# A change to a kernel

A Trainium2 kernel in Tile. Each change is traced through the code before it is run; then its result is given, and at the end why.

## The inputs

From the reference program:

~~~python
D_MODEL = 1024
BATCH = 1
SEQ = 128
DEPTH = 2
DEC_BATCH = 1
DEC_SEQ = 1024
PAST_LEN = 128
GRID_W = 64
HEAD_DIM = 64
A_HEADS = 8
A_KV_HEADS = 2
A_GROUP = A_HEADS // A_KV_HEADS
B_HEADS = 4
WINDOW = 128
BLOCK = 128
N_BAND = -(-WINDOW // BLOCK)
ROPE_BASE = 10000.0
ATT_SIZES = [A_HEADS * HEAD_DIM, A_KV_HEADS * HEAD_DIM, A_KV_HEADS * HEAD_DIM,
             B_HEADS * 2 * HEAD_DIM, B_HEADS * 2 * HEAD_DIM, B_HEADS * 2 * HEAD_DIM]
ATT_IN = sum(ATT_SIZES)
ATT_OUT = A_HEADS * HEAD_DIM + B_HEADS * 2 * HEAD_DIM
D_RNN = 1280
RNN_BLOCKS = 10
RNN_BW = D_RNN // RNN_BLOCKS
CONV_W = 4
CONV_LEFT = (CONV_W - 1) // 2
RGLRU_C = 8.0
D_FF = 4 * D_MODEL
N_ATT = (DEPTH + 1) // 2
N_REC = DEPTH // 2
EPS = 1e-6
SCALE = HEAD_DIM ** -0.5
NEG = -1e30
kernel_name = 'hybrid_diffusion_prefix_step'
F32 = jnp.float32
~~~

The reference program's inputs, by name, type and shape:

~~~text
x_prompt: float32 [1, 128, 1024]
x_sample: float32 [1, 1024, 1024]
cache_a_k: float32 [1, 1, 128, 2, 64]
cache_a_v: float32 [1, 1, 128, 2, 64]
cache_b_k: float32 [1, 1, 128, 4, 128]
cache_b_v: float32 [1, 1, 128, 4, 128]
state_fwd: float32 [1, 1, 1280]
state_bwd: float32 [1, 1, 1280]
c: float32 [1, 1024]
c_ctx: float32 [1024]
norm1: float32 [2, 1024]
norm2: float32 [2, 1024]
w_ada: float32 [2, 1024, 6144]
b_ada: float32 [2, 6144]
w_mlp1: float32 [2, 1024, 4096]
w_mlp2: float32 [2, 4096, 1024]
att_w_in: float32 [1, 1024, 2304]
att_w_out: float32 [1, 1024, 1024]
att_sink: float32 [1, 8]
att_lam_qk: float32 [1, 4, 64]
att_subln: float32 [1, 128]
rec_w_in: float32 [1, 1024, 2560]
rec_conv_w: float32 [1, 4, 1280]
rec_conv_b: float32 [1, 1280]
rec_w_a: float32 [1, 2, 10, 128, 128]
rec_b_a: float32 [1, 2, 1280]
rec_w_x: float32 [1, 2, 10, 128, 128]
rec_b_x: float32 [1, 2, 1280]
rec_lam: float32 [1, 2, 1280]
rec_w_out: float32 [1, 1280, 1024]
final_norm: float32 [1024]
~~~

## The kernel

This version passes the check below. Parts that the changes do not touch are left out, as marked.

~~~python
from contextlib import ExitStack
import concourse.bass as bass
import concourse.tile as tile
from concourse import mybir
from concourse._compat import with_exitstack
F32 = mybir.dt.float32
F16 = mybir.dt.float16
BF16 = mybir.dt.bfloat16
I32 = mybir.dt.int32
AF = mybir.ActivationFunctionType
ALU = mybir.AluOpType
AX = mybir.AxisListType.X
PSUM = bass.MemoryType.PSUM
DRAM = bass.MemoryType.DRAM
P = 128
D = 1024
KD = D // P
LAT = 1024
CTX = 128
NT = LAT + CTX
KW = NT + CTX
# ... lines 22 to 25 left out
NRB = 10
DRNN = NRB * P
# ... lines 28 to 39 left out
STB = 6
# ... lines 41 to 47 left out
class Net:
# ... lines 49 to 56 left out
        self.ps = pool("acc", 1, space=PSUM).tile([P, 4096], F32, tag="ps", name="ps")
        self.turn = self.aturn = self.sturn = 0
        self.loads = self.nc.sync
# ... lines 60 to 91 left out
        self.nc.vector.tensor_reduce(t, src, axis=AX, op=ALU.max, apply_absolute_value=True)
# ... lines 93 to 96 left out
        ps = self.bank(0)[:, o:]
# ... lines 98 to 111 left out
    def split(self, hi, lo, src, s=None, eng=None):
# ... lines 113 to 121 left out
    def stage_buffer(self, i=None):
        pool, n = self.stg
        i = self.sturn = (self.sturn + 1 if i is None else i) % n
        return pool.tile([P, self.wsize], F32, tag=f"st{i}", name=f"st{i}")
    def stage(self, ap, kt, m, i=None):
        st = self.stage_buffer(i)
        v = st[:, :kt * m].rearrange("p (k m) -> p k m", k=kt)
        self.loads.dma_start(out=v, in_=ap)
# ... lines 130 to 165 left out
        ps = self.bank(0)
# ... lines 167 to 178 left out
        self.sc = self.ctile([P, KD, 32], "sc")
# ... lines 180 to 193 left out
        self.bada = (bt[:, 0:48], bt[:, 48:96])
        pn = self.rows_to_cols("pn", [tl(a["norm1"]), tl(a["norm2"])], rp, "pn")
        self.norm = {(1, 0): pn[:, 0:8], (1, 1): pn[:, 8:16], (2, 0): pn[:, 16:24], (2, 1): pn[:, 24:32]}
        self.mod = [self.ctile([P, 48, 2], f"mod{l}") for l in range(2)]
# ... lines 198 to 249 left out
    def norm_params(self, l, which):
# ... lines 251 to 257 left out
        A, B = AB[:, 0], AB[:, 1]
# ... lines 259 to 273 left out
    def norm_chunk(self, X, c, rst, A, B, tmp, pooled=POOLED):
# ... lines 275 to 308 left out
    def normed(self, X, rst, np_, tmp, keep=False):
        def after(c):
            if c == 0:
                self.h, self.u = self.new_h(0), {}
            self.h_chunk(self.h, c)
            A, B = (np_[0] if isinstance(np_, list) else np_)[:2]
            self.u[c] = self.norm_chunk(X, c, rst, A, B, tmp[c] if keep else tmp, () if keep else POOLED)
        return after
    def finish_chunk(self, X, sq, rst, c, m, tmp, i=None):
# ... lines 318 to 322 left out
        if i == 0:
            nc.scalar.activation(q, X[:, m, a:b], AF.Square)
        else:
            t = tmp()[:, :n]
            nc.scalar.activation(t, X[:, m, a:b], AF.Square)
            eng = nc.vector if i >= 6 and c != 1 else nc.gpsimd
            eng.tensor_tensor(q, q, t, op=ALU.add)
        if i == KD - 1:
            ps = self.bank()
            bl = BLKS[c]
            for i, blk in enumerate(bl):
# ... lines 334 to 338 left out
    def residual(self, X, plan, xin, sq, rst, tmp, ahead, after):
        nc = self.nc
        def evac(ps, m, gc, c):
            a, b = CH[c]
            s = STREAM[c]
            nc.vector.scalar_tensor_tensor(X[:, m, a:b], ps[:, a:b], gc[:, s:s + 1], xin(m)[:, a:b], op0=ALU.mult, op1=ALU.add)
        def evac_all(ps, m, gc):
            x = xin(m)
            for s, (a, b) in zip(STREAM, CH) if isinstance(x, Cols) else enumerate(SEG):
                nc.vector.scalar_tensor_tensor(X[:, m, a:b], ps[:, a:b], gc[:, s:s + 1], xin(m)[:, a:b], op0=ALU.mult, op1=ALU.add)
# ... lines 349 to 354 left out
        for n in range(full):
# ... lines 356 to 358 left out
            if n == AH:
                ahead()
# ... lines 361 to 363 left out
            for c in range(3):
                self.finish_chunk(X, sq, rst, c, m, tmp)
        tail = [ent(n) for n in range(full, len(plan))]
        pss = [self.acct() for _ in tail]
        for c in range(3):
            for ps, (m, ws, hs, gc) in zip(pss, tail):
                self.gemm(ps, ws, hs, chunks=CH[c:c + 1])
                evac(ps, m, gc, c)
                self.finish_chunk(X, sq, rst, c, m, tmp)
            if c:
                after(c - 1)
        after(2)
    def mlp_first(self, l):
        w = self.first = Quad(self, self.a["w_mlp1"][l][:, 0:256].rearrange("(k p) m -> p k m", p=P), True)
        w.load()
        w.at = self.sturn
# ... lines 380 to 386 stand in the diff
        A, B, z, gate = np_
        NP = DFF // 256
        y = self.sm.tile([P, NP, 5], F32, tag="my", name="my", bufs=1)
        Ws, gcs, G, F, BT = {}, {}, {}, {}, {}
        pp = self.bank(1)[:, :2 * P]
        ends = [0, 0, 0]
        def load(it):
            kind, i, c = it
            if kind == "U":
                w = Quad(self, w1[:, 256 * i:256 * i + 256].rearrange("(k p) m -> p k m", p=P), True)
            else:
                w = Quad(self, w2[512 * i:512 * i + 512, 512 * c:512 * c + 512].rearrange("(k p) m -> p k m", p=P), False)
            Ws[it] = w
            w.load(seq.index(it) + 1 + first)
        def bits(it):
            kind, i, c = it
            w = Ws[it]
            if it != seq[0]:
# ... lines 405 to 414 left out
        def product(ps, ws, hs, first=True, last=True):
            n = len(ws)
            for k in range(n):
                for i, (a, b) in enumerate(((0, 0), (0, 1), (1, 0))):
                    nc.tensor.matmul(ps, ws[k][a], hs[k][b], start=first and k == 0 and i == 0, stop=last and k == n - 1 and i == 2,
                                     skip_group_check=not (first and last))
# ... lines 421 to 423 left out
        def block(w, j, H, tiles, out):
# ... lines 425 to 428 left out
            def p1():
                st["a"] = acc()
                product(st["a"], w.block(0, 0, 0, j), H["B11"], last=False)
                st["x"] = tiles("x")
                nc.scalar.activation(st["x"], st["a"], AF.Copy)
            def p2():
                product(st["a"], w.block(0, 0, 1, j), H["B21"], False)
                out(0, 0, st["a"])
            def prompt():
                for o in range(2):
                    product(pp[:, o * P:(o + 1) * P], w.block(0, o, 0, j) + w.block(0, o, 1, j), H["prompt"])
                out(None, 2, pp)
            def p6():
                st["b"] = acc()
                product(st["b"], w.block(1, 0, 0, j), H["T2"])
                st["y"] = add(tiles("y"), "b", "x")
            def p5():
                st["d"] = acc()
                product(st["d"], w.block(1, 1, 1, j), H["T1"])
# ... lines 448 to 480 left out
        def up(p):
            w = Ws["U", p, 0]
            f = F[p] = {}
            sc = y[:, p, 1:2]
# ... lines 485 to 529 left out
        def down(i, c):
            w, gc = Ws["D", i, c], gcs[i, c]
            pairs = G[2 * i], G[2 * i + 1]
            H = {n: [g[n] for g in pairs] for n in ("B11", "B21", "B22", "T1", "T2", "T3", "T4")}
            H["prompt"] = [g["prompt"][k] for k in range(2) for g in pairs]
            last = i == NP // 2 - 1
            def outs(j):
                def out(o, cc, t):
                    for o_ in range(2) if o is None else (o,):
                        m = 2 * j + o_
                        X_ = X[:, 4 * c + m, slice(*CH[cc])]
                        t_ = t[:, o_ * P:(o_ + 1) * P] if o is None else t
                        v.scalar_tensor_tensor(X_, t_, gc[:, m, STREAM[cc]:STREAM[cc] + 1], X_, op0=ALU.mult, op1=ALU.add)
                        if last:
                            finish(cc, 4 * c + m, ends[cc])
                            ends[cc] += 1
                return out
            def tiles(n, j=0):
                if n in ("22", "21"):
                    n = "t" if (n == "21") == (last and c == 1) else n
                return None if len(n) == 2 else R(("d" if j == 0 else "e") + n)
            if last and c:
                b = [block(w, j, H, lambda n, j=j: tiles(n, j), outs(j)) for j in range(2)]
                for j in range(2):
                    yield from (b[j][n] for n in ("1", "p", "2", "6", "7_", "4"))
                for n in ("5_", "3_"):
                    for j in range(2):
                        yield b[j][n]
                for cc in (0, 2, 1):
                    after(cc)
            else:
                for j in range(2):
                    b = block(w, j, H, tiles, outs(j))
                    yield from (b[n] for n in ORDER)
        def spread():
            h, u = self.h, self.u
            part = lambda k, c: tuple(t[:, slice(*CH[c])] for t in h[k])
            K4 = range(KD // 2)
# ... lines 568 to 570 left out
            BT["prompt"] = [part(k, 2) for k in range(KD)]
            dB = self.sm.tile([P, KD // 2], F32, tag="dB", name="dB", bufs=2)
# ... lines 573 to 575 left out
            for k in K4:
# ... lines 577 to 579 left out
                for n, t, b in (("T2", u22, B[:, 4 + k, 0:1]), ("T1", u11, None), ("T3", u12, dB[:, k:k + 1]), ("T4", u21, None)):
                    if n == "T1":
                        r = self.hk.tile([P, 2, 512], F16, tag=f"hk{k}_1", name=f"hk{k}_1")
                        hi, lo = r[:, 0], r[:, 1]
                    else:
                        hi, lo = f16(f"{n}_{k}")
                    BT[n].append((hi, lo))
# ... lines 587 to 589 left out
                        nc.scalar.activation(hi, t, AF.Identity, bias=b)
                        v.scalar_tensor_tensor(lo, t, b, hi, op0=ALU.add, op1=ALU.subtract)
        seq = [("U", 0, 0), ("U", 1, 0)]
        for i in range(NP // 2):
            seq += ([("U", 2 * i + 2, 0)] if 2 * i + 2 < NP else []) + [("D", i, 0), ("D", i, 1)]
# ... lines 595 to 622 stand in the diff
                bits(seq[n + 2])
        for n, it in enumerate(seq):
            todo = pieces(n)
            kind, i, c = it
            if (kind, i) == ("D", NP // 2 - 1):
                ahead(c)
            for k, step in enumerate(up(i) if kind == "U" else down(i, c)):
                step()
                if kind == "U" or k % 2:
                    next(todo, None)
            for _ in todo:
# ... lines 634 to 639 left out
            elif c and 2 * i + 2 < NP:
                hidden(2 * i + 2)
    def attention_setup(self, es):
        nc, a, tc = self.nc, self.a, self.tc
        v = nc.vector
        one = self.one = es.enter_context(tc.tile_pool(name="a1", bufs=1))
        two = self.two = es.enter_context(tc.tile_pool(name="a2", bufs=2))
# ... lines 647 to 651 left out
        t = two.tile([P, KW], F32, tag="t", name="t", bufs=1)
        o = 0
        for i, n in enumerate(self.cap):
            w = self.cap[n].shape[1]
            nc.sync.dma_start(out=t[:, o:o + w], in_=self.cap[n])
            v.tensor_reduce(cm[:, i:i + 1], t[:, o:o + w], axis=AX, op=ALU.max, apply_absolute_value=True)
# ... lines 658 to 664 stand in the diff
        lz = one.tile([P, 8], F32, tag="lz", name="lz")
        lp = lamt[:, 4:6]
        v.tensor_tensor(lp, lamt[:, 0:4:2], lamt[:, 1:4:2], op=ALU.mult)
        v.tensor_reduce(lz[:, 0:2], lp, axis=AX, op=ALU.add)
        nc.scalar.activation(lz[:, 0:2], lz[:, 0:2], AF.Exp)
        v.tensor_tensor(lz[:, 2:3], lz[:, 0:1], lz[:, 1:2], op=ALU.subtract)
        v.tensor_scalar(lz[:, 2:3], lz[:, 2:3], LAM_INIT, None, op0=ALU.add)
        nc.scalar.activation(lz[:, 3:4], lz[:, 2:3], AF.Abs)
        v.tensor_scalar(lz[:, 3:4], lz[:, 3:4], float(NT), 1.0, op0=ALU.mult, op1=ALU.add)
        nc.scalar.activation(lz[:, 3:4], lz[:, 3:4], AF.Ln)
# ... lines 675 to 681 stand in the diff
        v.tensor_copy(self.mkb[:, 2], self.ident)
    def attention(self, np_, es):
        nc, a, tc = self.nc, self.a, self.tc
        v = nc.vector
        A, B, z, gate = np_
# ... lines 687 to 689 left out
        one, two = self.one, self.two
        late = es.enter_context(tc.tile_pool(name="a3", bufs=2))
        cos, sin = self.rope
        ln_c, neg_lam, sink, mkb, cap = self.ln_c, self.neg_lam, self.sink, self.mkb, self.cap
        tmp = lambda: two.tile([P, KW], F32, tag="t", name="t", bufs=1)
        def cached(n, c0, w):
            t = two.tile([P, P], F32, tag="ck", name="ck")
# ... lines 697 to 709 left out
        oD = self.dram.tile([8, P, 2, NT], F16, tag="oD", name="oD")
# ... lines 711 to 713 left out
        todo = [("ka", 0), ("qa", 0), ("va", 0)]
        for h in range(4):
            todo += [("kb", h), ("qb", h)] + ([("qa", h + 1)] if h < 3 else []) + [("vb", h)]
        chunks = self.two_chunks + [self.chunk(w_in, col[k] + P * h) for k, h in todo[2:]]
        def prep(i):
            ch = chunks[i]
            kind, h = todo[i]
# ... lines 721 to 739 left out
        def tail(i, ps):
            kind, h = todo[i]
            q = res["q", kind, h]
            c = P * h
            if kind[0] == "v":
                V = (one if kind == "va" else late).tile([P, 2, 10, P], F16, tag=kind, name=kind)
# ... lines 746 to 748 left out
                t = two.tile([P, P], F32, tag="vo", name="vo", bufs=1)
# ... lines 750 to 767 left out
            off, n = (CTX, KW) if key else (0, NT)
            t = tmp()
            nc.scalar.activation(t[:, off:off + NT], ps[:, :NT], AF.Copy, scale=q[:, 3:4])
            if key:
# ... lines 772 to 781 stand in the diff
                nc.gpsimd.tensor_tensor(l2, l2, t2, op=ALU.add)
                yield
            if key:
                pk = self.bank(0)[:, 2 * P:]
                nc.tensor.transpose(pk[:, 0:P], ckt, self.ident)
                nc.tensor.transpose(pk[:, P:2 * P], t[:, KW - CTX:KW], self.ident)
                nc.scalar.activation(t[:, 0:CTX], pk[:, 0:P], AF.Copy, scale=q[:, 0:1])
                o = two.tile([P, P], F32, tag="vo", name="vo", bufs=1)
# ... lines 790 to 796 stand in the diff
            yield
            r = []
            for x in range(2):
                rows = slice(64 * x, 64 * x + 64)
                T = (one if kind == "ka" else two if kind == "qa" else late).tile([P, 2 if key else 1, n], F16, tag=f"{kind}{x}", name=f"{kind}{x}")
                for p in range(2):
                    nc.sync.dma_start(out=T[64 * p:64 * p + 64, :, :], in_=H[rows, :, :n] if key else H[rows, p:p + 1, :n])
                r.append(T)
# ... lines 805 to 810 left out
        def finish(w):
            for _ in work[w]:
                pass
        def projections():
            for i in range(2):
                for _ in prep(i):
                    pass
            self.setup_rest()
            first = [self.acct(1), self.acct(0)]
            self.gemm_by_chunks(first, [[(chunks[i].v[0][:, k], chunks[i].v[1][:, k]) for k in range(KD)] for i in range(2)])
            chunks[2].load()
            work["prep"] = prep(2)
            for i, ps in enumerate(first):
                for _ in tail(i, ps):
                    next(work["prep"], None)
            for i, (kind, h) in list(enumerate(todo))[2:]:
                finish("prep")
                W = chunks[i]
                if i + 1 < len(chunks):
                    chunks[i + 1].load()
                    work["prep"] = prep(i + 1)
                ps = self.acct(1)
                for k in range(KD):
                    if kind[0] == "v":
                        for blk in ((0, 1), (2,), (3,), (4,), (5,), (6,), (7,), (8,))[k]:
                            for kk in range(KD):
                                for p, (x, y) in enumerate(((0, 0), (1, 0), (0, 1))):
                                    nc.tensor.matmul(ps[:, blk * P:(blk + 1) * P], self.h[kk][x][:, blk * P:(blk + 1) * P], W.v[y][:, kk, :],
                                                     start=kk == 0 and p == 0, stop=kk == KD - 1 and p == 2)
                    else:
                        self.mm(ps, (W.v[0][:, k], W.v[1][:, k]), self.h[k], CH, k == 0, k == KD - 1)
                    if k == KD - 1:
                        finish("tail")
# ... lines 844 to 846 left out
            finish("tail")
        def transposed(W, nb):
            WT = late.tile([P, 18, P], F16, tag="WT", name="WT", bufs=4)
            nc.sync.dma_start_transpose(out=WT[:, :nb, :], in_=W)
            return WT
        class Unit:
            def high(u):
                S = u.whole()
                n = S.shape[1]
                u.W = late.tile([P, 2 * NT], F16, tag="W", name="W")[:, :2 * n]
# ... lines 857 to 868 left out
            def last(u):
# ... lines 870 to 938 left out
        class UnitB(Unit):
# ... lines 940 to 953 left out
            def peak(u, x):
                if x == 0:
                    u.S = late.tile([P, 2 * NT], F32, tag="S", name="S")[:, :2 * u.nk].rearrange("p (x n) -> p x n", x=2)
                    u.st = late.tile([P, 10], F32, tag="stB", name="stB", bufs=5)
# ... lines 958 to 976 left out
            def out(u):
                nb, V = u.nb, res["vb", u.h]
                u.po = self.bank(0)[:, P:2 * P]
                for bi, vb in enumerate(u.vbl):
                    for p, (wv, vv) in enumerate(((0, 0), (1, 0), (0, 1))):
                        nc.tensor.matmul(u.po, u.WT[:, wv * nb + bi, :], V[:, vv, vb, :], start=bi == 0 and p == 0, stop=bi == nb - 1 and p == 2)
            def store(u):
                i = u.n % 2
                ot = u.otile()
                if i == 0:
                    res["ss"] = late.tile([P, 12], F32, tag="ss", name="ss")
                u.ss = res["ss"]
                nc.scalar.activation(ot, u.po, AF.Copy, scale=u.st[:, 8:9])
                jk = late.tile([P, P], BF16, tag="jk", name="jk", bufs=1)
# ... lines 991 to 1001 left out
        for _ in range(KD):
            next(pr)
            piece()
        finish("tail")
# ... lines 1006 to 1013 stand in the diff
            done[0] += 1
            return next(pr, 0) != 0
        def slices(t):
            lead = int(t // 9)
            part = min(1.0, (t - 9 * lead) / LEAD)
            target = 32 * lead + 32 * part if lead < 3 else 96 + 24 * part
            while done[0] < target and advance():
                pass
        def ensure(kind, h):
            while (kind, h) not in res:
                if work["tail"].gi_frame is None and not advance():
                    raise AssertionError
                next(work["tail"], None)
        def adas():
            if len(ada.loaded) < 2:
                ada.load()
            ada.step()
        live = set()
        def start(u):
            if u.kind == "B":
                ensure("kb", u.h)
                ensure("qb", u.h)
                u.scores(0)
# ... lines 1037 to 1051 left out
        def store(u):
            u.store()
            live.discard(u)
            if not live:
                while late_ends:
                    end(*late_ends.pop(0))
        def end(us):
            if live:
                late_ends.append((us,))
                return
            pt = self.bank(0)
            for i, u in enumerate(us):
# ... lines 1064 to 1067 left out
        for us, first, table in ((ua, -9, PLAN_A), (ub, 0, PLAN_B)):
            for i, u in enumerate(us):
# ... lines 1070 to 1073 left out
                if u.last():
# ... lines 1075 to 1080 left out
                for k, o in table:
                    t = max(t + 1e-4, first + i + o)
                    if k in fs:
                        events.append((t, fs[k]))
        for p in range(-9, 36 + 4):
            for o in PLAN_SLICE:
                events.append((p + o, lambda t=p + o: slices(t + 9)))
            for o in PLAN_TAIL:
                events.append((p + o, lambda: piece(("tail",))))
            for o in PLAN_PREP:
                events.append((p + o, lambda: piece(("prep",))))
            for o in PLAN_ADA:
                events.append((p + o, adas))
        for _, f in sorted(events, key=lambda e: e[0]):
            f()
        while ada.todo:
            ada.load()
            ada.step()
        while ada.step():
            pass
        inv_o = self.ctile(1, "inv_o")
        v.tensor_copy(inv_o, oq[:, 4:5])
        return oD, inv_o
    def recurrent(self, np_, tps, xD2):
        nc, a, tc = self.nc, self.a, self.tc
        v = nc.vector
        A, B, z, mod = np_[0]
# ... lines 1108 to 1117 left out
        def bits(kind, c):
            w = W[kind, c]
            w.bits()
            sc = taps[kind, c] = tps.tile([P, 16], F32, tag="taps", name="taps")
            v.tensor_tensor(sc[:, 8:9], invh, w.q[:, 1:2], op=ALU.mult)
            if kind == "x":
                cw, cb = self.conv_bound
                v.tensor_scalar(sc[:, 14:15], w.q[:, 2:3], z[:, 2:3], 32.0, op0=ALU.mult, op1=ALU.mult)
                v.tensor_scalar(sc[:, 14:15], sc[:, 14:15], cw, cb, op0=ALU.mult, op1=ALU.add)
                v.tensor_scalar(sc[:, 14:15], sc[:, 14:15], 1e-6, None, op0=ALU.max)
                self.pow2(sc[:, 11:13], sc[:, 14:15], 15)
                v.tensor_tensor(sc[:, 13:14], sc[:, 12:13], sc[:, 12:13], op=ALU.mult)
                v.tensor_tensor(sc[:, 8:9], sc[:, 8:9], sc[:, 11:12], op=ALU.mult)
                v.tensor_scalar(sc[:, 9:11], self.convb[:, 2 * c:2 * c + 2], sc[:, 11:12], None, op0=ALU.mult)
                v.tensor_scalar(sc[:, 0:8].rearrange("p (j n) -> p j n", j=4), self.convw[:, :, 2 * c:2 * c + 2], sc[:, 8:9], None, op0=ALU.mult)
        def whole(kind, c):
            w = W[kind, c] = win(kind, c)
            w.load()
# ... lines 1136 to 1139 left out
        def common(i, k0, k1):
            inv, cc = pk[:, NRB + 2 * i:NRB + 2 * i + 1], pk[:, NRB + 2 * i + 1:NRB + 2 * i + 2]
            two = lambda t: t.rearrange("p (c t) -> p c t", t=2)
            v.tensor_tensor(two(pk[:, k0:k1]), two(yq[:, k0:k1, 1]), rw[:, k0 // 2:k1 // 2, 1].unsqueeze(2).to_broadcast([P, (k1 - k0) // 2, 2]),
# ... lines 1144 to 1153 left out
        def part(m):
            hi = self.wp.tile([P, self.wsize], F16, tag="hi", name="hi")
            lo = self.wp.tile([P, self.wsize], F16, tag="lo", name="lo")
            st, _ = self.stage(w_out[:early * P, m * P:(m + 1) * P].rearrange("(k p) m -> p k m", p=P), early, P)
# ... lines 1158 to 1160 left out
        def part_split(w, i, stage):
            hi, lo, src = w
# ... lines 1163 to 1171 left out
        def cols(m):
            st, _ = self.stage(w_out[:, m * P:(m + 1) * P].rearrange("(k p) m -> p k m", p=P), NRB, P)
            src = st[:, :DRNN]
# ... lines 1175 to 1182 left out
        with ExitStack() as es:
            two = es.enter_context(tc.tile_pool(name="r2", bufs=2))
            late = []
            def conv_start(n, ps):
                sc = taps["x", n // 2]
                xx[n] = two.tile([P, NT], F32, tag="xx", name="xx")
                nc.scalar.activation(xx[n], ps[:, :NT], AF.Identity, scale=sc[:, 2 + n % 2:3 + n % 2], bias=sc[:, 9 + n % 2:10 + n % 2])
            def conv(n, ps, js):
                x, sc = xx[n], taps["x", n // 2]
# ... lines 1192 to 1264 left out
            def step(n, Tp):
# ... lines 1266 to 1273 left out
                def load():
                    if w:
                        w.load()
                    gate_weights(n + 1)
# ... lines 1278 to 1341 left out
                def rows():
                    t, _ = self.stage(w_out[(n - 1) * 256:n * 256, :].rearrange("(k p) m -> p k m", p=P), 2, D)
# ... lines 1344 to 1369 left out
            with tc.manual_schedule(engines={mybir.EngineType.Activation, mybir.EngineType.DVE, mybir.EngineType.PE}):
# ... lines 1371 to 1398 left out
                def first(m):
                    gc = self.sm.tile([P, 2], F32, tag="gco", name="gco", bufs=8)
                    v.tensor_scalar(gc, mod[:, m, :], first_inv[0], None, op0=ALU.mult)
# ... lines 1402 to 1405 left out
                first(0)
# ... lines 1407 to 1416 left out
                first(1)
            ps = self.bank()
            nc.tensor.transpose(ps[:2 * NRB, :P], fin.rearrange("p d n -> p (d n)"), self.ident)
            ft = two.tile([2 * NRB, P], F32, tag="ft", name="ft", bufs=1)
# ... lines 1421 to 1423 left out
        def entry(m):
            gc = self.sm.tile([P, 2], F32, tag="gco", name="gco", bufs=8)
            v.tensor_scalar(gc, mod[:, m, :], inv, None, op0=ALU.mult)
# ... lines 1427 to 1429 left out
        yield [lambda m=m: entry(m) for m in range(KD)], xk
    def run(self):
        nc, a, tc, ctx = self.nc, self.a, self.tc, self.ctx
        v = nc.vector
        xD = self.dram.tile([KD, P, NT], F32, tag="xD", name="xD")
# ... lines 1435 to 1438 left out
        with tc.tile_pool(name="rows", bufs=1, side="right") as rp:
            self.setup(rp)
            with ExitStack() as es, tc.tile_pool(name="xt", bufs=1, side="right") as xp, tc.tile_pool(name="xu", bufs=3, side="right") as tp:
                ada = Ada(self, [(0, 0)], 1, lambda: xp.tile([P, 1024], F32, tag="st", name="st", bufs=STB),
                          lambda: tp.tile([P, 512], F32, tag="u", name="u"))
                X = xp.tile([P, KD, NT], F32, tag="X", name="X")
                ss = self.ctile(9, "ss0")
                def block(blk):
                    xt = xp.tile([P, D], F32, tag="xt", name="xt", bufs=4)
                    src = a["x_prompt"][0] if blk == 8 else a["x_sample"][0, blk * P:(blk + 1) * P, :]
                    self.last_x = nc.sync.dma_start(out=xt, in_=src)
# ... lines 1450 to 1453 left out
                    for k in range(KD):
                        nc.tensor.transpose(ps[:, k * P:(k + 1) * P], xt[:, k * P:(k + 1) * P], self.ident)
                    dst = X[:, :, blk * P:(blk + 1) * P]
                    srcv = ps[:, :D].rearrange("p (k t) -> p k t", k=KD)
                    nc.scalar.activation(dst[:, 0:4], srcv[:, 0:4], AF.Copy)
                    v.tensor_copy(dst[:, 4:8], srcv[:, 4:8])
# ... lines 1460 to 1471 stand in the diff
                        for ch in self.two_chunks:
                            ch.load(st=xp.tile([P, 1024], F32, tag="stw", name="stw", bufs=2))
                            ch.peak()
                            ch.bits()
                            ch.high()
# ... lines 1477 to 1483 stand in the diff
                        for _ in block(blk):
                            pass
                es.enter_context(tc.issue_after(self.last_x.ins))
                while ada.step():
# ... lines 1488 to 1490 left out
                for c in range(3):
# ... lines 1492 to 1495 left out
                    self.norm_chunk(X, c, rst, np1[0], np1[1], lambda: tp.tile([P, 512], F32, tag="u", name="u"))
                self.attention_setup(att)
                for c0, c1 in CH:
                    nc.sync.dma_start(out=xD[:, :, c0:c1].rearrange("k p t -> p k t"), in_=X[:, :, c0:c1])
        self.ada_todo = [(0, 1), (0, 2)] + [(1, t) for t in range(3)]
        oD, inv_o = self.attention(np1, att)
        att.close()
        np2 = self.norm_params(0, 2)
        xD2 = self.dram.tile([KD, P, NT], F32, tag="xD2", name="xD2")
# ... lines 1505 to 1508 left out
        with tc.tile_pool(name="X0", bufs=1) as xp, ExitStack() as es:
            X = xp.tile([P, KD, NT], F32, tag="X", name="X")
            buf = Bufs()
            buf.first(es.enter_context(tc.tile_pool(name="ra0", bufs=1)))
            buf.second(es.enter_context(tc.tile_pool(name="rb0", bufs=1)))
            sq = [buf("f0"), buf("f1"), buf("f2")[:, :P]]
# ... lines 1515 to 1517 left out
            for k in range(KD):
                for c, (c0, c1) in enumerate(CH):
                    nc.sync.dma_start(out=oc[c][k], in_=oD[k, :, :, c0:c1])
            w_out = a["att_w_out"][0]
            def entry(m):
                self.stg, self.wp, self.wsize = wa_set if m < 2 else wm_set
                hi, lo, q = self.wcols(w_out, m * P, P)
                nc.sync.dma_start(out=X[:, m], in_=xD[m])
                gc = self.sm.tile([P, 2], F32, tag="gco", name="gco", bufs=8)
                v.tensor_scalar(gc, np1[3][:, m, :], q[:, 1:2], inv_o, op0=ALU.mult, op1=ALU.mult)
                return m, [(hi[:, k], lo[:, k]) for k in range(KD)], o, gc
            plan = [lambda m=m: entry(m) for m in range(KD)]
            def ahead():
                wa.close()
                buf.third(es.enter_context(tc.tile_pool(name="rt0", bufs=1)))
                self.mlp_first(0)
            u = buf.ring(*KEEP)
            self.residual(X, plan, lambda m: X[:, m], sq, rst2, buf.ring("f3", "f4", "f5"), ahead,
                          self.normed(X, rst2, np2, [u, u, buf.ring("gt")], True))
            rst3 = self.rstd_cols("c")
            tps = ctx.enter_context(tc.tile_pool(name="taps", bufs=5, side="right"))
            tmp = buf.ring("T3_0", "T3_1", "T3_2", "T3_3", "T4_0", "T4_1")
            sqs = []
            def finish(c, m, i):
                if not sqs:
                    sqs.extend([buf("T2_0"), buf("T2_1"), buf("T2_2")[:, :P]])
                self.finish_chunk(X, sqs, rst3, c, m, tmp, i)
            nps = []
            def ahead(c):
                if c == 0:
# ... lines 1548 to 1554 stand in the diff
        yes = ExitStack()
        yp = yes.enter_context(tc.tile_pool(name="y1", bufs=1, side="right"))
        plan, xk = rec.send(yp)
        with tc.tile_pool(name="X1", bufs=1) as xp, ExitStack() as es:
            X = xp.tile([P, KD, NT], F32, tag="X", name="X")
            buf = Bufs()
            buf.first(es.enter_context(tc.tile_pool(name="ra1", bufs=1)))
            hk = lambda k, c: self.hk.tile([P, CH[c][1] - CH[c][0]], F32, tag=f"hk{k}_{c}", name=f"hk{k}_{c}")
            sq = [hk(7, c) for c in range(3)]
            rst4 = self.rstd_cols("d")
            def xin(m):
                if m < 2:
                    return xk[m]
                if m not in seen:
                    nc.sync.dma_start(out=X[:, m], in_=xD2[m])
                    seen.add(m)
                return X[:, m]
            seen = set()
            u = buf.ring(*KEEP)
            self.residual(X, plan, xin, sq, rst4, Ring([lambda i=i: hk(i, 1) for i in range(3, 7)]), lambda: self.mlp_first(1),
                          self.normed(X, rst4, np4, [u, u, buf.ring("gt")], True))
            yes.close()
            buf.second(es.enter_context(tc.tile_pool(name="rb1", bufs=1)))
            buf.third(es.enter_context(tc.tile_pool(name="rt1", bufs=1)))
# ... lines 1579 to 1581 left out
            tmp = buf.ring("T3_0", "T3_1", "T3_2", "T3_3")
            ots = Ring([lambda i=i: hk(i // 2, i % 2) for i in range(16)])
            def finish(c, m, i):
                if not sqs:
                    sqs.extend([buf("T2_0"), buf("T2_1"), buf("T2_2")[:, :P]])
                self.finish_chunk(X, sqs, rst5, c, m, tmp, i)
            def scales(c):
                for i in range(2 - 2 * c):
                    t = buf(f"T4_{i}").rearrange("p (k c) -> p k c", k=4)
                    for k in range(4):
                        v.tensor_scalar(t[:, k], self.ident, self.fnorm[:, 4 * i + k:4 * i + k + 1], None, op0=ALU.mult)
                        dg.append(t[:, k])
            def final(c):
                for blk in BLKS[c]:
                    dst = self.o[0][0] if blk == 8 else self.o[1][0, blk * P:(blk + 1) * P, :]
                    r = rst5[:, blk:blk + 1]
                    for i in range(2):
                        ps = self.bank()
                        for k in range(4):
                            nc.tensor.matmul(ps[:, k * P:(k + 1) * P], X[:, 4 * i + k, blk * P:(blk + 1) * P], dg[4 * i + k], start=True, stop=True)
# ... lines 1602 to 1607 left out
            self.mlp(1, X, np4, buf, finish, scales, final)
# ... lines 1609 to 1615 left out
class Bufs:
    def __init__(self):
        self.pools = []
    def first(self, p):
# ... lines 1620 to 1622 left out
    def third(self, p):
        self.t = p
    def __call__(self, tag):
        k = tag[0]
        if tag == "gp":
            return self.b.tile([P, 2, 2 * P], F16, tag=tag, name=tag, bufs=3)
# ... lines 1629 to 1631 left out
        if k == "e":
            tag = {"ex": "f0", "ey": "f1", "ew": "f2", "et": "f3"}[tag]
        return pool.tile([P, 512], F32, tag=tag, name=tag, bufs=2 if k == "g" else 1)
    def ring(self, *tags):
        return Ring([lambda t=t: self(t) for t in tags])
# ... lines 1637 to 1654 stand in the diff
        n = self.net
        nc = n.nc
        while self.loaded or self.todo:
# ... lines 1658 to 1671 stand in the diff
            yield True
            tr = n.bank(self.bank)
# ... lines 1674 to 1684 stand in the diff
        self.net, self.ap, self.kt, self.m, self.n = net, ap, kt, m, kt * m
    def load(self, i=None, st=None):
        if st is None:
            st = self.net.stage_buffer(i)
        self.st = st
        self.last = self.net.loads.dma_start(out=st[:, :self.n].rearrange("p (k m) -> p k m", k=self.kt), in_=self.ap)
    def rows(self):
        self.t = self.net.rowmax(self.st[:, :self.n])
    def over(self):
        n = self.net
# ... lines 1695 to 1699 left out
    def bits(self):
        self.net.pow2(self.q, self.q[:, 2:3], 15)
    def high(self):
        n = self.net
        self.hi = n.wp.tile([P, n.wsize], F16, tag="hi", name="hi")
        n.nc.scalar.activation(self.hi[:, :self.n], self.st[:, :self.n], AF.Copy, scale=self.q[:, 0:1])
    def low(self):
        n = self.net
        lo = n.wp.tile([P, n.wsize], F16, tag="lo", name="lo")
# ... lines 1709 to 1713 left out
class Quad(Chunk):
    def __init__(self, net, ap, up):
        super().__init__(net, ap, 8 if up else 4, 256 if up else 512)
        self.up = up
    def peak(self):
        n = self.net
# ... lines 1720 to 1726 left out
    def bits(self, inv=None):
        n, q = self.net, self.q
# ... lines 1729 to 1734 left out
    def parts(self):
        n = self.net
        v = [n.wp.tile([P, n.wsize], F16, tag=tag, name=tag) for tag in ("hi", "lo")]
        self.v.append(v)
        for i in range(2):
            c = slice(1024 * i, 1024 * i + 1024)
            sc = self.q[:, 0:1] if self.up else self.q[:, 4 + i:5 + i]
            n.nc.scalar.activation(v[0][:, c], self.st[:, c], AF.Copy, scale=sc)
            n.nc.vector.scalar_tensor_tensor(v[1][:, c], self.st[:, c], sc, v[0][:, c], op0=ALU.mult, op1=ALU.subtract)
# ... lines 1744 to 1746 left out
        for _ in self.parts():
            pass
    def prepare(self):
        self.v = []
        yield from self.parts()
        e = self.net.nc.gpsimd
        if self.up:
            a = self.st.rearrange("p (k t o c) -> p o k t c", k=2, t=4, o=2)
            each = [lambda o, k: a[:, o, k]]
        else:
            a = self.st.rearrange("p (t k j o c) -> p o k j t c", t=2, k=2, j=2, o=2)
            each = [lambda o, k, j=j: a[:, o, k, j] for j in range(2)]
        for b in each:
            e.tensor_tensor(b(1, 1), b(1, 0), b(1, 1), op=ALU.add)
            e.tensor_tensor(b(1, 0), b(0, 0), b(1, 0), op=ALU.subtract)
            e.tensor_tensor(b(0, 0), b(1, 1), b(0, 0), op=ALU.subtract)
            e.tensor_tensor(b(0, 1), b(0, 1), b(0, 0), op=ALU.subtract)
        yield
        yield from self.parts()
# ... lines 1766 to 1821 left out
~~~

## The check

Each version is built for the chip and then run in the instruction-level simulator with its race detector on. The run must end, and the outputs must be finite and agree with the reference within bounds. A version can fail by a data race, a semaphore race, a deadlock, NaN or inf, wrong values, a read of memory that it has not written, or a refusal by the build. The simulator fills memory that was never written with NaN and refuses most reads of bytes that still belong to an earlier tile. Tile gives a tile its slot at its first write; tiles of one tag take their slots in the order in which the code first writes them, while other ready work may be reordered; a deadlock over slots is found when the kernel is built.

## Change 1, to the kernel above

~~~diff
--- before.py
+++ after.py
@@ -380,7 +380,7 @@
         w.peak()
         w.bits()
         w.plain()
-    def mlp(self, l, X, np_, R, finish, ahead, after, ada_todo=()):
+    def mlp(self, l, X, np_, R, finish, ahead, after):
         nc = self.nc
         v = nc.vector
         w1, w2 = self.a["w_mlp1"][l], self.a["w_mlp2"][l]
@@ -595,28 +595,17 @@
             seq += [("U", 2 * i + 3, 0)] if 2 * i + 3 < NP else []
         Ws[seq[0]] = self.first
         first = self.first.at + 1
-        ada = Ada(self, ada_todo, 0, None, lambda: R("dt"))
         load(seq[1])
         bits(seq[0])
         Ws[seq[1]].peak()
         bits(seq[1])
         def pieces(n):
-            if n and ada.todo:
-                ada.stage = lambda: self.stage_buffer(n + 1 + first)
-                ada.load(4)
-            elif n + 2 < len(seq):
+            if n + 2 < len(seq):
                 load(seq[n + 2])
             yield
             if n + 1 < len(seq):
-                for k, _ in enumerate(Ws[seq[n + 1]].prepare()):
+                for _ in Ws[seq[n + 1]].prepare():
                     yield
-                    if k == 0:
-                        while ada.loaded:
-                            ada.step()
-                        for _ in range(3):
-                            ada.step()
-                        if n + 2 < len(seq) and seq[n + 2] not in Ws:
-                            load(seq[n + 2])
             if n + 2 < len(seq):
                 Ws[seq[n + 2]].peak()
                 yield
@@ -658,7 +647,7 @@
             o += w
         self.across(cm[:, 4:8], cm[:, 0:4])
         self.cmax = {"ka": cm[:, 4:5], "va": cm[:, 5:6], "kb": cm[:, 6:7], "vb": cm[:, 7:8]}
-        lamt = two.tile([P, 512], F32, tag="t2", name="t2", bufs=1)[:, :384].rearrange("p (a e) -> p a e", a=6)
+        lamt = two.tile([P, 512], F32, tag="HL", name="t2", bufs=1)[:, :384].rearrange("p (a e) -> p a e", a=6)
         nc.sync.dma_start(out=lamt[:, 0:4], in_=a["att_lam_qk"][0].partition_broadcast(P))
         self.sink = one.tile([P, 8], F32, tag="sink", name="sink")
         nc.sync.dma_start(out=self.sink, in_=a["att_sink"][0].partition_broadcast(P))
@@ -675,7 +664,7 @@
         v.tensor_scalar(lz[:, 3:4], lz[:, 3:4], -1.0, LN2_14, op0=ALU.mult, op1=ALU.add)
         v.tensor_scalar(lz[:, 4:5], lz[:, 2:3], -1.0, None, op0=ALU.mult)
         self.ln_c, self.neg_lam = lz[:, 3:4], lz[:, 4:5]
-        mk = two.tile([P, 512], F32, tag="t2", name="t2", bufs=1)[:, :2 * P].rearrange("p (a t) -> p a t", a=2)
+        mk = two.tile([P, 512], F32, tag="HL", name="t2", bufs=1)[:, :2 * P].rearrange("p (a t) -> p a t", a=2)
         nc.sync.dma_start(out=mk, in_=a["consts"][:, P:3 * P].rearrange("p (a t) -> p a t", a=2))
         self.mkb = one.tile([P, 3, P], BF16, tag="mkb", name="mkb")
         v.tensor_copy(self.mkb[:, 0:2], mk)
@@ -772,10 +761,12 @@
                 ckt = cached(kind[1] + "_k", c, P)
             yield
             lat = t[:, off:off + LAT]
+            H = two.tile([P, 2, KW], F16, tag="HL", name="HL", bufs=1)
+            flat = H.rearrange("p a n -> p (a n)").bitcast(F32)
             for half in range(2):
                 sl = slice(512 * half, 512 * half + 512)
                 l2 = lat[:, sl]
-                t2 = two.tile([P, 512], F32, tag="t2", name="t2", bufs=1)
+                t2 = flat[:, sl]
                 v.stream_shuffle(t2, l2, mask=[(i + 16) % 32 for i in range(32)])
                 nc.gpsimd.tensor_tensor(l2, l2, cos[:, sl], op=ALU.mult)
                 nc.gpsimd.tensor_tensor(t2, t2, sin[:, sl], op=ALU.mult)
@@ -790,7 +781,6 @@
                 nc.scalar.activation(o, pk[:, P:2 * P], AF.Copy, scale=q[:, 1:2])
                 nc.sync.dma_start(out=nak if kind == "ka" else nbk[:, c:c + P], in_=o)
             yield
-            H = two.tile([P, 2, KW], F16, tag="HL", name="HL", bufs=1)
             nc.scalar.activation(H[:, 0, :n], t[:, :n], AF.Copy)
             nc.gpsimd.tensor_tensor(H[:, 1, :n], t[:, :n], H[:, 0, :n], op=ALU.subtract)
             yield
@@ -1006,8 +996,8 @@
         ua = [UnitA(j, n) for j in range(4) for n in range(9)]
         ub = [UnitB(h, n) for h in range(4) for n in range(9)]
         def sa():
-            return late.tile([P, 512], F32, tag="sa", name="sa", bufs=3)
-        ada = Ada(self, self.ada_todo, 1, sa, lambda: late.tile([P, 512], F32, tag="sa", name="at", bufs=3))
+            return late.tile([P, 1024], F32, tag="sa", name="sa", bufs=2)
+        ada = Ada(self, self.ada_todo, 1, sa, lambda: late.tile([P, 512], F32, tag="sa", name="at", bufs=2))
         ada.load()
         done = [0]
         def advance():
@@ -1460,12 +1450,12 @@
                     yield
                 self.two_chunks = [self.chunk(a["att_w_in"][0], c0) for c0 in (512, 0)]
                 for _ in range(2):
-                    ada.load(2)
+                    ada.load()
                 for blk in range(4):
                     g = block(blk)
                     next(g)
                     for _ in range(2):
-                        ada.load(2)
+                        ada.load()
                         ada.step()
                     if blk == 1:
                         self.setup_norms(rp)
@@ -1477,7 +1467,7 @@
                             ch.low()
                     next(g)
                 while ada.todo:
-                    ada.load(2)
+                    ada.load()
                     ada.step()
                 with tc.issue_after(ada.last.ins):
                     for blk in range(4, 9):
@@ -1548,7 +1538,7 @@
                     nps.extend([self.norm_params(1, 1), self.norm_params(1, 2), self.recurrent(nps, tps, xD2)])
                 else:
                     next(nps[2])
-            self.mlp(0, X, np2, buf, finish, ahead, self.normed(X, rst3, nps, tmp), [(1, t) for t in range(3, 3)])
+            self.mlp(0, X, np2, buf, finish, ahead, self.normed(X, rst3, nps, tmp))
             np4, rec = nps[1:]
             for k in range(KD):
                 nc.sync.dma_start(out=xD2[k], in_=X[:, k])
@@ -1637,18 +1627,16 @@
 class Ada:
     def __init__(self, net, todo, bank, stage, tmp):
         self.net, self.bank, self.stage, self.tmp = net, bank, stage, tmp
-        self.todo = [(l, t, k, g) for l, t in todo for k in range(KD) for g in range(4)]
+        self.todo = [(l, t, h, k) for l, t in todo for h in range(2) for k in range(KD)]
         self.loaded = []
         self.g = self.steps()
-    def load(self, n=1):
+    def load(self):
         if self.todo:
-            l, t, k, g = self.todo[0]
-            n = min(n, 4 - g)
-            del self.todo[:n]
+            l, t, h, k = self.todo.pop(0)
             st = self.stage()
-            c = t * 2048 + 512 * g
-            self.last = self.net.loads.dma_start(out=st[:, :512 * n], in_=self.net.a["w_ada"][l][k * P:(k + 1) * P, c:c + 512 * n])
-            self.loaded.append((l, t, k, g, n, st))
+            c = t * 2048 + 1024 * h
+            self.last = self.net.loads.dma_start(out=st, in_=self.net.a["w_ada"][l][k * P:(k + 1) * P, c:c + 1024])
+            self.loaded.append((l, t, h, k, st))
     def step(self):
         return next(self.g, None)
     def steps(self):
@@ -1658,14 +1646,14 @@
             if not self.loaded:
                 yield False
                 continue
-            l, third, k, g0, w, st = self.loaded.pop(0)
-            if k == 0 and g0 == 0:
+            l, third, h, k, st = self.loaded.pop(0)
+            if k == 0 and h == 0:
                 ps = n.bank(self.bank)
-            for g in range(w):
-                nc.tensor.matmul(ps[32 * (g0 + g):32 * (g0 + g) + 32, :], n.sc[:, k, :], st[:, 512 * g:512 * g + 512],
-                                 start=k == 0, stop=k == KD - 1, tile_position=(0, 32 * (g0 + g)))
+            for g in range(4):
+                nc.tensor.matmul(ps[32 * g:32 * g + 32, 256 * h:256 * h + 256], n.sc[:, k, :], st[:, 256 * g:256 * g + 256],
+                                 start=k == 0, stop=k == KD - 1, tile_position=(0, 32 * g))
             yield True
-            if k < KD - 1 or g0 + w < 4:
+            if k < KD - 1 or h == 0:
                 continue
             t = self.tmp()
             nc.scalar.activation(t, ps, AF.Copy)
@@ -1674,11 +1662,12 @@
             for s in range(4):
                 nc.tensor.transpose(tr[:, s * P:(s + 1) * P], t[:, s * P:(s + 1) * P], n.ident)
             yield True
-            m = n.mod[l][:, 16 * third:16 * third + 16, :].rearrange("p (g s) c -> p g s c", s=4)
-            src = tr.rearrange("p (s g z) -> p g s z", s=4, g=4)
-            b = n.bada[l][:, 16 * third:16 * third + 16].rearrange("p (g s) -> p g s", s=4)
-            for c in range(2):
-                nc.vector.tensor_tensor(m[:, :, :, c], src[:, :, :, c], b, op=ALU.add)
+            m = n.mod[l][:, 16 * third:16 * third + 16, :].rearrange("p (h g s) c -> p h g s c", h=2, g=4)
+            src = tr.rearrange("p (h s g z) -> p h g s z", h=2, s=2, g=4)
+            b = n.bada[l][:, 16 * third:16 * third + 16].rearrange("p (h g s) -> p h g s", h=2, g=4)
+            for i in range(2):
+                for c in range(2):
+                    nc.vector.tensor_tensor(m[:, i, :, :, c], src[:, i, :, :, c], b[:, i], op=ALU.add)
             yield True
 class Chunk:
     def __init__(self, net, ap, kt, m):
~~~

### Trace

1. The hunks in order.
 - `mlp` loses `ada_todo` and its `Ada`. `pieces` loses the Ada loads and steps. The call loses its last argument.
 - `lamt` and `mk` move from tag "t2" to tag "HL" in pool `two`, bufs=1.
 - In `tail`, `H` (tag "HL") is taken before the rotary loop, and `t2` becomes a slice of an F32 view of it.
 - In `attention`, "sa" goes from [P, 512] bufs=3 to [P, 1024] bufs=2; the "at" tile shares the tag.
 - In `run`, `ada.load(2)` becomes `ada.load()`.
 - `Ada` uses pieces (l, t, h, k) of 1024 columns, PSUM halves of 256 columns on four quadrants, and new views on `mod`, `tr` and `bada`.

2. MLP removal. The old argument was `[(1, t) for t in range(3, 3)]`, which is empty; the second call gave none. `ada.todo` and `ada.loaded` were therefore empty, so `load` always went by `elif n + 2 < len(seq)`. The inner `if ... seq[n + 2] not in Ws` was false, since the piece was already loaded. The `ada.step()` calls only yielded False. No instruction or wait disappears.

3. Is the column mapping right? Piece h covers columns 1024h to 1024h+1023. Group g goes to partitions 32g, PSUM columns 256h onward. After the transposes, block s = 2h+s' holds column 1024h + 256g + 128s' + q, at free index 256h + 128s' + 32g + z. The view `(h s g z)` reads exactly that. The target index 8h + 2g + s' is the view `(h g s)`. The operands `m[:, i, :, :, c]`, `src[:, i, :, :, c]` and `b[:, i]` are all [P, 4, 2], with one PSUM input. For h=1, g=3, s'=1 the index is 15, the last. The values are right.

4. Does `start=k == 0` at h=1 destroy half 0? Todo runs h=0 with k=0..7, then h=1. The Trainium skill's PSUM page says that the first matmul flag clears the bits of the bank and quadrant and leaves the data. Half 0 ended at k=7 and is not accumulated again, so its sums stand. The matmul is [128, 32] by [128, 256], output at partitions 32g with `tile_position=(0, 32 * g)`, which is legal. The evacuation waits for k=7, h=1 by `if k < KD - 1 or h == 0: continue`.

5. Setup stage. `xp.tile([P, 1024], ...)` matches `out=st`. Per third, the old `load(2)` made 2 pieces for each of 8 k, 16 in all; the new list is 2 x 8 = 16. Its temporary "u" is a separate tag in `tp`, so it does not compete with "st" (bufs STB = 6).

6. Does the HL sharing overwrite something live? `H` is 2 x 1280 x 2 = 5120 bytes, so the F32 view has 1280 columns; `sl` reaches 1024. Each half is read by the add `l2, l2, t2` before `nc.scalar.activation(H[:, 0, :n], ...)` writes over it, in one tile, so the dependencies are tracked. In setup, `lamt` is last read by the first products and reduce into `lz`, before `mk` is written, and `mk` is last read by the `mkb` copy. Then the first `tail` takes the slot. Successive tails run one after another, with `finish("tail")` between them, so no old H is read after the new one's first write. This closes.

7. Space: "t2" frees 2048 bytes in `two`; "sa" grows from 3 x 2048 = 6144 to 2 x 4096 = 8192 bytes in `late`. The sum is unchanged.

8. Do two "sa" slots suffice? The driver is
 `if len(ada.loaded) < 2: ada.load()` followed by `ada.step()`, after one initial `ada.load()`.
 Number the pieces of the first third 1 to 16. Initially piece 1 is loaded, slot 0. First trip: load piece 2, slot 1; the step pops piece 1 and issues its matmuls; loaded = [2]. Second trip: load piece 3, which takes slot 0 after piece 1's matmuls; the step consumes piece 2. A middle trip, the eighth: load 9, consume 8 (h=0, k=7), `continue`. All these live on two slots.

9. The last trips of the third. Trip 16 loads piece 17 and consumes piece 16 (h=1, k=7); the generator stops at `yield True` with loaded = [17]. Trip 17: `len(ada.loaded)` is 1, so piece 18 is loaded and takes the slot that piece 16 freed. Now pieces 17 and 18 hold both slots. Then `step()` resumes past the `continue` test and runs `t = self.tmp()` and `nc.scalar.activation(t, ps, AF.Copy)`. That `t` is the "at" tile, tag "sa", a third live tile of the tag. In the earlier version bufs=3 gave it a slot.

10. Can a slot be freed first? Slot order within the tag is fixed: 17, 18, then "at". Piece 17 is released by its matmuls. Those come, in the code, after this activation, on `ps = n.bank(self.bank)` for k == 0 and h == 0, with self.bank = 1. Could the scheduler lift them forward? The body of `bank` is left out; its argument use elsewhere, `self.bank(0)[:, P:2 * P]` and `self.bank(0)[:, 2 * P:]`, places fixed columns of a fixed bank, so bank(1) is one bank. Piece 17's matmul overwrites what the activation must still read, and also `tr`, taken from `n.bank(self.bank)`, so it must follow the activation. Hence the activation waits for the release of 17 or 18, that release waits for matmuls on bank 1, and those wait for the activation. The cycle is closed. Piece 18 accumulates in the same bank after 17, so it frees no slot either.

11. Is the state reached whatever PLAN_ADA holds? If the events run out early, `while ada.todo: ada.load(); ada.step()` also loads before each step, with a piece pending. `self.ada_todo` has five thirds, 80 pieces, so the end of the first third is met with pieces left to load.

12. Weighing: mapping, PSUM flags, HL sharing and the MLP removal close. The "sa" cycle does not depend on the schedule; only the unseen body of `bank` leaves a doubt. The forecast is a deadlock over slots, found when the kernel is built.

Verdict before the run: it deadlocks (chance of passing: 6 in 100).

### Result

The version deadlocked.

~~~text
DeadlockException: Deadlock detected!
Tile at_1802 (needed by I-1803, InstActivation from kernel.py::1659) is waiting for a slot of tag 'sa' of pool 'a3' (bufs=2); all of that tag's slots are held by sa_1724, sa_1800.
Tile st0_8341 (needed by I-8342, InstDMACopy from kernel.py::1679) is waiting for a slot of tag 'st0' (without tag= or offset=, a tile's tag is its name) of pool 'stga' (bufs=1); all of that tag's slots are held by st0_8323.
Tile st1_8555 (needed by I-8556, InstDMACopy from kernel.py::1679) is waiting for a slot of tag 'st1' (without tag= or offset=, a tile's tag is its name) of pool 'stgm' (bufs=1); all of that tag's slots are held by st1_8359.
Tile st0_8656 (needed by I-8657, InstDMACopy from kernel.py::1679) is waiting for a slot of tag 'st0' (without tag= or offset=, a tile's tag is its name) of pool 'stgm' (bufs=1); all of that tag's slots are held by st0_8454.
If the tiles on a line above must be live at the same time, raise bufs= for their tag or give some of them another tag.
  line 1807, in kernel: with tile.TileContext(nc, schedule_with_timeline_sim=True) as tc:
~~~

## Trying a fix

Steps 9 and 10 found it: at_1802 is the evacuation tile at line 1659; sa_1724 and sa_1800 are the next third's pieces. The activation must precede another load. If the closing `while ada.todo` loop meets pieces, it needs the two-piece cap too. The st0/st1 waits are likely downstream.

~~~diff
--- before.py
+++ after.py
@@ -1085,6 +1085,5 @@
             f()
         while ada.todo:
-            ada.load()
-            ada.step()
+            adas()
         while ada.step():
             pass
@@ -1653,6 +1652,6 @@
                 nc.tensor.matmul(ps[32 * g:32 * g + 32, 256 * h:256 * h + 256], n.sc[:, k, :], st[:, 256 * g:256 * g + 256],
                                  start=k == 0, stop=k == KD - 1, tile_position=(0, 32 * g))
-            yield True
             if k < KD - 1 or h == 0:
+                yield True
                 continue
             t = self.tmp()
~~~

Piece 16's matmuls and the activation now share a step, so the tag's order is 16, 17, "at", 18. The "at" tile takes 16's slot, and piece 18 waits only for the transposes. The cap keeps this order in later thirds. No space is added. Each third needs one step fewer, which might matter to the left-out body of `while ada.step():` in `run`. A fault hidden behind the staging waits also remains possible. Chance of passing: 83 in 100.

The patched version passed the check.

The pass confirms that the slots of "sa" no longer close a cycle, and that no stall on st0 or st1 remains; it was not run on a chip. The patch cures the fault and keeps two slots. It gives up the yield between a third's last matmuls and the activation, and extra loads in the closing loop. Whether that loop meets pieces rests on left-out `PLAN_ADA`; no run tested its hunk alone.

## Why change 1 failed

Tiles of one tag that must be live together need that many slots, as the message's own advice has it; the order in which the code first writes them and the waits of their last readers decide which tiles these are. Before the change, bufs=3 covered the two pieces that `adas` allows plus the "at" tile.

On a chip. The build stops while the instructions are being ordered, so no program exists and nothing reaches a chip.

The trace in hindsight. Steps 9 and 10 decided it and hold. Step 2 is false in one clause: "The `ada.step()` calls only yielded False." With `todo` and `loaded` both empty, `while self.loaded or self.todo:` ends at once, so `step()` returns None; no instruction is affected. Step 6 is inexact in one clause: no `finish("tail")` stands between the first two tails, which the loop `for _ in tail(i, ps):` runs out one after the other; its conclusion is not affected. These counts recompute: 16 pieces a third, 80 in all, 2048 bytes freed against 2048 added. Step 10 rested partly on the left-out body of `bank`; the result settles that neither holder was released. The patched version keeps the mapping, HL sharing and flags of steps 3, 4 and 6, and passed with them.

To carry over. When prefetched tiles and a temporary share a tag, count the prefetched tiles that the code writes before the temporary and whose consumers must wait for it; bufs must exceed that count.
